# A change to a kernel

A Trainium2 kernel in raw Bass. Each change is traced through the code before it is run; then its result is given, and at the end why.

## The inputs

From the reference program:

~~~python
D_MODEL = 1024
BATCH = 1
SEQ = 1024
DEPTH = 1
SSM_GROUP = 16
SSM_GROUPS = 32
SSM_WIDTH = SSM_GROUP * SSM_GROUPS
SSM_STATE = 64
HEAD_DIM = 64
HEADS_PER_GROUP = 8
ATTN_PATTERNS = ((128, 1), (512, 4), (2048, 16))
N_ATTN_GROUPS = 3
ATTN_WIDTH = HEADS_PER_GROUP * HEAD_DIM
QKV_WIDTH = N_ATTN_GROUPS * ATTN_WIDTH
QBLK = 128
IN_WIDTH = SSM_WIDTH + 3 * QKV_WIDTH + 2 * D_MODEL
SPLIT_POINTS = (SSM_WIDTH, SSM_WIDTH + QKV_WIDTH, SSM_WIDTH + 2 * QKV_WIDTH,
                SSM_WIDTH + 3 * QKV_WIDTH, SSM_WIDTH + 3 * QKV_WIDTH + D_MODEL)
N_EXPERTS = 64
TOP_K = 8
N_EXPERT_GROUPS = 8
TOPK_GROUPS = 4
EXPERT_HIDDEN = 256
SHARED_HIDDEN = 256
ROUTED_SCALE = 2.5
DISPATCH_BLK = 128
LN_EPS = 1e-5
DEEPNORM_ALPHA = (2 * DEPTH) ** 0.25
DEEPNORM_BETA = (8 * DEPTH) ** -0.25
kernel_name = "s5_dilated_attn_gated_moe_deepnorm"
~~~

The reference program's inputs, by name, type and shape:

~~~text
x: float32 [1, 1024, 1024]
w_in: float32 [1, 1024, 7168]
b_in: float32 [1, 7168]
ssm_lam_re: float32 [1, 32, 64]
ssm_lam_im: float32 [1, 32, 64]
ssm_log_dt: float32 [1, 32]
ssm_b_re: float32 [1, 32, 64, 16]
ssm_b_im: float32 [1, 32, 64, 16]
ssm_c_re: float32 [1, 32, 16, 64]
ssm_c_im: float32 [1, 32, 16, 64]
ssm_d: float32 [1, 32, 16]
w_glu: float32 [1, 512, 512]
w_br_ssm: float32 [1, 512, 1024]
w_br_attn: float32 [1, 512, 1024]
w_out: float32 [1, 1024, 1024]
ln1_g: float32 [1, 1024]
ln1_b: float32 [1, 1024]
router_w: float32 [1, 1024, 64]
router_bias: float32 [1, 64]
exp_w_gate: float32 [1, 64, 1024, 256]
exp_w_up: float32 [1, 64, 1024, 256]
exp_w_down: float32 [1, 64, 256, 1024]
sh_w_gate: float32 [1, 1024, 256]
sh_w_up: float32 [1, 1024, 256]
sh_w_down: float32 [1, 256, 1024]
ln2_g: float32 [1, 1024]
ln2_b: float32 [1, 1024]
~~~

## The kernel

This version passes the check below. Parts that the changes do not touch are left out, as marked.

~~~python
from contextlib import ExitStack
import numpy as np
import concourse.bass as bass
from concourse import mybir
F32 = mybir.dt.float32
F32R = mybir.dt.float32r
BF16 = mybir.dt.bfloat16
FP16 = mybir.dt.float16
I32 = mybir.dt.int32
ALU = mybir.AluOpType
ACT = mybir.ActivationFunctionType
AX = mybir.AxisListType
P = 128
D = 1024
L = 1024
KD = D // P
NT = L // P
# ... lines 18 to 49 left out
        self.before, self.n, self.per_turn = self.base + self.n, 0, per_turn
# ... lines 51 to 54 left out
def mm3(eng, out, lh, ll, rh, rl, first, last):
    eng.matmul(out, lh, rh, start=first, stop=False, skip_group_check=True)
    eng.matmul(out, lh, rl, start=False, stop=False, skip_group_check=True)
    return eng.matmul(out, ll, rh, start=False, stop=last, skip_group_check=True)
class Memory:
    def __init__(self, nc, stack):
        self.nc, self.stack, self.sems = nc, stack, []
        stack.callback(self.clear)
    def clear(self):
        if self.sems:
            self.nc.clear_and_free_semaphores(self.sems)
            self.nc.all_engine_barrier()
    def sb(self, name, shape, dt=F32):
        return self.stack.enter_context(self.nc.sbuf_tensor(name, shape, dt))
    def ps(self, name, shape, dt=F32):
        return self.stack.enter_context(self.nc.psum_tensor(name, shape, dt))
    def sem(self, name):
        self.sems.append(self.nc.alloc_semaphore(name))
        return self.sems[-1]
def constants(nc, m):
# ... lines 75 to 82 left out
    def write(pool):
# ... lines 84 to 93 left out
        ch.do(pool.tensor_tensor(odd, odd, near, ALU.subtract))
# ... lines 95 to 109 left out
def s5_parameters(pool, sem, t, out):
# ... lines 111 to 143 left out
    for part in (6.28125, 1.9350051879882812e-3, 3.0199159819e-7):
        ts(b, n, -part, 0.0, ALU.mult, ALU.add)
# ... lines 146 to 167 left out
    for o, x, y, op in ((out["fac_re"], m1, lbi, ALU.add), (out["fac_im"], lbi, m1, ALU.subtract)):
# ... lines 169 to 177 left out
    for j in range(2, T + 1):
        tt(a, pr[:, :, j - 1], lbr, ALU.mult)
        tt(b, pi[:, :, j - 1], lbi, ALU.mult)
        tt(pr[:, :, j], a, b, ALU.subtract)
# ... lines 182 to 191 left out
def mixer_input(nc, m, cst, io, xT_hi, xT_lo, keep, scr):
    with ExitStack() as stack:
# ... lines 194 to 240 left out
        staged, turned, copied_u, copied_w = a.sem("s5_staged"), a.sem("s5_turned"), a.sem("s5_ut"), a.sem("s5_wt")
# ... lines 242 to 253 left out
        def split_hi(act, n):
# ... lines 255 to 257 left out
            act.activation(w_hi[:, n % WR, :], w_raw[:, n % KD, :], ACT.Copy).then_inc(w_hi_made, 1)
        def s5_operators(dve, ch):
# ... lines 260 to 264 left out
            for part, (o, op) in enumerate(((0, ALU.subtract), (1, ALU.add))):
                ch(dve.tensor_tensor(pb[0], b_raw[:, part, :, :], fr, ALU.mult))
                ch.do(dve.tensor_tensor(pb[1], b_raw[:, 1 - part, :, :], fi, ALU.mult))
                ch.do(dve.tensor_tensor(b_bar[:, part, :, :], pb[0], pb[1], op))
# ... lines 269 to 274 left out
            ch.do(dve.tensor_tensor(c_pow[:, 0], pp[0], pp[1], ALU.subtract))
            ch(dve.tensor_tensor(pp[0], cc[0], li, ALU.mult))
            ch.do(dve.tensor_tensor(pp[1], cc[1], lr, ALU.mult))
            ch.do(dve.scalar_tensor_tensor(out=c_pow[:, 1], in0=pp[0], scalar=-1.0, in1=pp[1],
                                           op0=ALU.mult, op1=ALU.subtract))
            ch.sync()
            dve.sem_inc(cpow_ready, 1)
        with nc.Block() as block:
# ... lines 283 to 315 left out
            def _(pe):
# ... lines 317 to 355 left out
                with pe.Fori(0, TURNS) as it:
# ... lines 357 to 361 left out
                    ins.then_inc(turned, 1)
                    pe.wait_ge(k_copied, it)
                    for g in range(4):
                        for part in range(2):
                            rhs = c_pow[:, part, bass.ds(2 * it + g // 2, 1), 0:T, :]
                            ins = pe.matmul(ps_k[0:SSM_C, g, :], b_pad[:, g, part, :],
                                            rhs.rearrange("p o t c -> p (o t c)"),
                                            start=(part == 0), stop=(part == 1))
# ... lines 370 to 373 left out
                    for j in range(2):
                        for part in range(2):
                            for g2 in range(2):
                                ins = pe.matmul(ps_v[64 * g2:64 * g2 + 64, j, part, :],
                                                wt_stage[:, j, part, 64 * g2:64 * g2 + 64],
# ... lines 379 to 382 left out
            def _(act):
# ... lines 384 to 398 left out
                act.activation(lam_rows[:, 2, :].rearrange("a (g n) -> a g n", g=2),
                               dt_rows[:, :].unsqueeze(2).broadcast_to((PAIRS, 2, SSM_N)), ACT.Copy).then_inc(dt_ready, 1)
                act.wait_ge(p_turned, 1)
                act.activation(keep["bias_T"][:, :], ps_x[:, 2, 0:NB_COL], ACT.Copy).then_inc(lam_copied, 1)
                for j in range(3):
                    act.activation(lam_raw[:, j, :], ps_x[:, 3, 32 * j:32 * j + PAIRS], ACT.Copy).then_inc(lam_copied, 1)
                for n in range(2 * NT):
                    act.wait_ge(x_turned, n + 1)
                    s, h = n // 2, n % 2
                    act.activation(xT_hi[:, 4 * h:4 * h + 4, s:L:NT],
                                   ps_x[:, n % 4, :].rearrange("p (k t) -> p k t", k=4), ACT.Copy).then_inc(x_hi_made, 1)
# ... lines 410 to 413 left out
                for j in range(4):
                    act.activation(c_col[:, j // 2, 8 * (j % 2):8 * (j % 2) + 8, :],
                                   ps_x[:, 2, P * j:P * j + P].rearrange("p (a c) -> p a c", c=SSM_C), ACT.Copy).then_inc(p_copied, 1)
                for n in range(WR, 2 * KD):
                    split_hi(act, n)
                with act.Fori(0, TURNS) as it:
                    act.wait_ge(turned, it + 1)
                    act.wait_ge(ut_kept, it)
                    act.wait_ge(v_done, it)
                    act.activation(ut_stage[:, :, :], ps_ut, ACT.Copy).then_inc(copied_u, 1)
                    act.activation(wt_stage[:, :, :, :], ps_wt, ACT.Copy).then_inc(copied_w, 1)
                    act.wait_ge(k_done, it + 1)
                    act.activation(k_resp[:, bass.ds(4 * it, 4), :], ps_k[0:SSM_C, :, :], ACT.Copy).then_inc(k_copied, 1)
            @block.vector
            def _(dve):
                ch = Chain(dve, dve_ch)
                def split_lo(n):
                    dve.wait_ge(w_hi_made, n + 1)
                    dve.tensor_tensor(w_lo[:, n % WR, :], w_raw[:, n % KD, :], w_hi[:, n % WR, :].bitcast(F32),
                                      ALU.subtract).then_inc(w_lo_made, 1)
                for n in range(2 * NT):
                    dve.wait_ge(x_hi_made, n + 1)
                    s, h = n // 2, n % 2
                    dve.tensor_tensor(xT_lo[:, 4 * h:4 * h + 4, s:L:NT], ps_x[:, n % 4, :].rearrange("p (k t) -> p k t", k=4),
                                      xT_hi[:, 4 * h:4 * h + 4, s:L:NT].bitcast(F32), ALU.subtract).then_inc(x_lo_made, 1)
# ... lines 439 to 457 left out
                def stage(it, first=False):
                    if not first:
                        dve.wait_ge(turned, it)
                    for j in range(2):
                        for n, (w, part) in enumerate((("re", 0), ("im", 1), ("re", 1), ("im", 0))):
                            power = par["rpow_" + w][:, bass.ds(2 * it + j, 1), :].rearrange("p o s -> p (o s)")
                            ins = dve.tensor_tensor(w_prod[:, n, j, :].rearrange("p (s c) -> p s c", s=T),
                                                    power.unsqueeze(2).broadcast_to((P, T, SSM_C)),
                                                    b_bar[:, part, bass.ds(2 * it + j, 1), :].broadcast_to((P, T, SSM_C)), ALU.mult)
# ... lines 467 to 470 left out
                    if not first:
                        dve.wait_ge(k_done, it)
                    for g in range(4):
                        for part in range(2):
                            rows = slice(64 * (g % 2), 64 * (g % 2) + 64)
                            ins = dve.tensor_scalar(b_pad[rows, g, part, :],
                                                    b_bar[rows, part, bass.ds(2 * it + g // 2, 1), :].rearrange("p o c -> p (o c)"),
# ... lines 478 to 480 left out
                    dve.tensor_tensor(w_stage[:, :, 0, :], w_prod[:, 0, :, :], w_prod[:, 1, :, :], ALU.subtract)
# ... lines 482 to 486 left out
                stage(0, first=True)
# ... lines 488 to 498 left out
def attention(nc, m, cst, io, xT_hi, xT_lo, keep, scr):
    with ExitStack() as stack:
        a = Memory(nc, stack)
        WR = 4
        NBLK, NU = 8, 16
# ... lines 504 to 511 left out
        nxt = [a.sb(n + "_next", [P, L]) for n in "qk"]
        cur = [a.sb(n + "_cur", [P, L]) for n in "qk"]
# ... lines 514 to 521 left out
        ld_qk = [a.sem("ld_qw"), a.sem("ld_kw")]
        vw_hi_made, vw_lo_made, vw_used, v_evac = a.sem("vw_hi_made"), a.sem("vw_lo_made"), a.sem("vw_used"), a.sem("v_evac")
        qk_hi_made = [a.sem("qw_hi_made"), a.sem("kw_hi_made")]
        qk_lo_made = [a.sem("qw_lo_made"), a.sem("kw_lo_made")]
        proj_done, proj_q_evac, proj_k_evac = a.sem("proj_done"), a.sem("proj_q_evac"), a.sem("proj_k_evac")
        cur_ready = a.sem("cur_ready")
        s_ready, m_ready, p_ready = a.sem("scores_ready"), a.sem("max_ready"), a.sem("probs_ready")
# ... lines 529 to 537 left out
        def has_before(g, blk):
            return (blk > 0, blk >= 4, False)[g]
        def block_before(g, blk):
            return (blk - 1, blk - 4, None)[g]
        def tokens(rows, g, blk, before=False):
            n = 2 * P if before else P
            if g == 0:
                at = P * blk - (P if before else 0)
                return rows[:, at:at + n]
            if g == 1:
                nb, r = divmod(blk, 4)
                at = 512 * nb + r - (512 if before else 0)
                return rows[:, at:at + 4 * (n - 1) + 1:4]
            return rows[:, blk:L:8]
# ... lines 552 to 557 left out
        def sp_store(sp, g, hp, half):
            cols = bass.ds(2 * ROW * hp, 2 * ROW)
# ... lines 560 to 568 left out
        def sp_turn(sp, g, hp, h, ahead):
            for half in range(2):
                if ahead:
# ... lines 572 to 574 left out
                sp.wait_ge(o_evac, NU * h + 8 * (half + 1))
                sp.wait_ge(p_ready, NU * h + 8 * (half + 1))
                sp_store(sp, g, hp, half)
        def act_split(act, which, n):
            act.wait_ge(ld_qk[which], 16 * n)
            act.wait_ge(proj_done, 4 * (n - 1) - (0 if which else 2)) if not (isinstance(n, int) and n == 1) else None
            act.activation(qk_hi[which][:, :, :], qk_raw[which][:, :, :], ACT.Copy).then_inc(qk_hi_made[which], 1)
        def dve_split(dve, which, n):
            dve.wait_ge(qk_hi_made[which], n)
            dve.tensor_tensor(qk_lo[which][:, :, :], qk_raw[which][:, :, :], qk_hi[which][:, :, :].bitcast(F32),
                              ALU.subtract).then_inc(qk_lo_made[which], 1)
        def pe_project(pe, step, h, steps_per=6):
            quarter, part = divmod(step, 4)
            which, half = divmod(quarter, 2)
            if part == 0:
                if half == 0:
                    pe.wait_ge(qk_lo_made[which], h + 1)
                if which == 0:
                    pe.wait_ge(proj_k_evac, 2 * h)
                else:
                    pe.wait_ge(proj_q_evac, 2 * h + half + 1)
            for k in (2 * part, 2 * part + 1):
                ins = mm3(pe, ps_p[:, quarter % 2, :], qk_hi[which][:, k, :], qk_lo[which][:, k, :],
                          xT_hi[:, k, 512 * half:512 * half + 512], xT_lo[:, k, 512 * half:512 * half + 512],
                          k == 0, k == KD - 1)
            if part == 3:
                ins.then_inc(proj_done, 1)
        def dve_q_evac(dve, half, h):
            dve.wait_ge(proj_done, 4 * h + half + 1)
            dve.tensor_scalar(nxt[0][:, 512 * half:512 * half + 512], ps_p[:, half, :],
                              keep["bias_T"][:, bass.ds(C_Q // P + h, 1)], DH ** -0.5, ALU.add, ALU.mult).then_inc(proj_q_evac, 1)
        def dve_k_evac(dve, half, h):
            dve.wait_ge(proj_done, 4 * h + half + 3)
            dve.tensor_scalar(nxt[1][:, 512 * half:512 * half + 512], ps_p[:, half, :],
                              keep["bias_T"][:, bass.ds(C_K // P + h, 1)], 0.0, ALU.add, ALU.add).then_inc(proj_k_evac, 1)
        def pe_turn(pe, g, hp, h, ahead):
            pe.wait_ge(cur_ready, 2 * h + 2)
            for u in range(NU + 2):
                if u < NU:
                    blk, h2 = unit(u)
                    rows = slice(64 * h2, 64 * h2 + 64)
                    before = has_before(g, blk)
                    out = ps_st[:, u % 2, 0:256 if before else P]
                    if u >= 2:
                        pe.wait_ge(p_ready, NU * h + u - 1)
                    mask = cst["mask_pair"][:, :] if g == 2 else cst["mask_band"][:, 0 if before else P:2 * P]
                    pe.matmul(out, identb[:, :], mask, start=True, stop=False, skip_group_check=True)
                    pe.matmul(out, tokens(cur[0][rows, :], g, blk), tokens(cur[1][rows, :], g, blk, before),
                              start=False, stop=True, skip_group_check=True).then_inc(s_ready, 1)
                    if ahead:
                        pe_project(pe, u, h + 1)
                if 1 <= u <= NU:
                    v = u - 1
                    blk, h2 = unit(v)
                    pe.wait_ge(p_ready, NU * h + v + 1)
                    if v >= 2:
                        pe.wait_ge((tc_even, tc_odd)[v % 2], 8 * h + v // 2)
                    for j in range(2 if has_before(g, blk) else 1):
                        ins = pe.transpose(ps_st[:, 2 + v % 2, P * j:P * j + P], probs[:, v % 2, P * j:P * j + P], ident[:, :])
                    ins.then_inc(t_ready, 1)
                if u >= 2:
                    v = u - 2
                    blk, h2 = unit(v)
                    pe.wait_ge((tc_even, tc_odd)[v % 2], 8 * h + v // 2 + 1)
                    pe.wait_ge(o_evac, NU * h + max(0, v - 1))
                    blocks = [block_before(g, blk), blk] if has_before(g, blk) else [blk]
                    for j, kb in enumerate(blocks):
                        ins = pe.matmul(ps_o[:, v % 2, 0:DH], probs_T[:, v % 2, P * j:P * j + P],
                                        v_cur[:, kb, bass.ds(P * hp + DH * h2, DH)],
                                        start=(j == 0), stop=(j == len(blocks) - 1))
                    ins.then_inc(o_ready, 1)
        def dve_turn(dve, g, hp, h, ahead):
            dve.wait_ge(s_ready, NU * h)
            dve.wait_ge(proj_q_evac, 2 * h + 2)
            dve.tensor_copy(cur[0][:, :], nxt[0][:, :]).then_inc(cur_ready, 1)
            for u in range(NU + 2):
                if u < NU:
                    blk, h2 = unit(u)
                    n = 256 if has_before(g, blk) else P
                    if u % 8 == 0:
                        dve.wait_ge(stored[u // 8], 16 * h)
                    dve.wait_ge(s_ready, NU * h + u + 1)
                    dve.tensor_reduce(o_stage[:, blk, ROW * h2 + DH + 1:ROW * h2 + DH + 2], ps_st[:, u % 2, 0:n],
                                      AX.X, ALU.max, negate=True).then_inc(m_ready, 1)
                if 1 <= u <= NU and (u - 1) % 2:
                    v = u - 1
                    n = 256 if has_before(g, unit(v)[0]) else P
                    dve.wait_ge(t_ready, NU * h + v + 1)
                    if v >= 2:
                        dve.wait_ge(o_ready, NU * h + v - 1)
                    dve.tensor_copy(probs_T[:, 1, 0:n], ps_st[:, 3, 0:n]).then_inc(tc_odd, 1)
                if u >= 2:
                    v = u - 2
                    blk, h2 = unit(v)
                    dve.wait_ge(o_ready, NU * h + v + 1)
                    dve.tensor_copy(o_stage[:, blk, ROW * h2:ROW * h2 + DH], ps_o[:, v % 2, 0:DH]).then_inc(o_evac, 1)
                if ahead:
                    if u == 1:
                        dve_split(dve, 1, h + 2)
                    if u == 10:
                        dve_split(dve, 0, h + 3)
                    if u in (4, 8):
                        dve_q_evac(dve, u // 4 - 1, h + 1)
                    if u in (12, 16):
                        dve_k_evac(dve, u // 4 - 3, h + 1)
        def act_turn(act, g, hp, h, ahead):
            act.wait_ge(s_ready, NU * h)
            act.wait_ge(proj_k_evac, 2 * h + 2)
            act.activation(cur[1][:, :], nxt[1][:, :], ACT.Copy).then_inc(cur_ready, 1)
            for u in range(NU + 1):
                if u < NU:
                    blk, h2 = unit(u)
                    n = 256 if has_before(g, blk) else P
                    act.wait_ge(m_ready, NU * h + u + 1)
                    if u >= 2:
                        act.wait_ge(t_ready, NU * h + u - 1)
                    at = ROW * h2 + DH
                    act.activation(probs[:, u % 2, 0:n], ps_st[:, u % 2, 0:n], ACT.Exp,
                                   bias=o_stage[:, blk, at + 1:at + 2],
                                   accum_out=o_stage[:, blk, at:at + 1]).then_inc(p_ready, 1)
                if u >= 1 and (u - 1) % 2 == 0:
                    v = u - 1
                    n = 256 if has_before(g, unit(v)[0]) else P
                    act.wait_ge(t_ready, NU * h + v + 1)
                    if v >= 2:
                        act.wait_ge(o_ready, NU * h + v - 1)
                    act.activation(probs_T[:, 0, 0:n], ps_st[:, 2, 0:n], ACT.Copy).then_inc(tc_even, 1)
                if ahead:
                    if u == 0:
                        act_split(act, 1, h + 2)
                    if u == 9:
                        act_split(act, 0, h + 3)
        def turns(eng, g, turn):
            n = HP if g < NG - 1 else HP - 1
            with eng.Fori(0, n) as hp:
                turn(eng, g, hp, HP * g + hp, True)
            if n < HP:
                turn(eng, g, n, HP * g + n, False)
        with nc.Block() as block:
            @block.sync
            def _(sp):
# ... lines 716 to 721 left out
                for g in range(NG):
                    sp.wait_ge(vw_lo_made, 2 * KD * g + KD)
                    sp_load_v(sp, g, 1)
                    sp.wait_ge(v_evac, 8 * g + 4)
# ... lines 726 to 729 left out
                for half in range(2):
                    sp.wait_ge(stored[half], 16 * NG * HP)
            @block.tensor
            def _(pe):
                for step in range(16):
                    pe_project(pe, step, 0)
                for g in range(NG):
                    for half in range(2):
                        if g or half:
                            pe.wait_ge(v_evac, 8 * g + 4 * half)
                        if g and not half:
                            pe.wait_ge(o_evac, NU * HP * g)
                            pe.wait_ge(tc_odd, 8 * HP * g)
                        for k in range(KD):
                            n = 2 * KD * g + KD * half + k
                            pe.wait_ge(vw_lo_made, n + 1)
                            for blk in range(NBLK):
                                lhs = [tokens(x[:, k, :], g, blk) for x in (xT_hi, xT_lo)]
                                ins = mm3(pe, ps_st[:, blk // 2, 256 * (blk % 2):256 * (blk % 2) + 256], lhs[0], lhs[1],
                                          w_hi[:, n % WR, :], w_lo[:, n % WR, :], k == 0 and blk % 2 == 0, k == KD - 1)
                            ins.then_inc(vw_used, 1)
                    pe.wait_ge(v_evac, 8 * (g + 1))
                    turns(pe, g, pe_turn)
            @block.scalar
            def _(act):
                act_split(act, 0, 1)
                act_split(act, 1, 1)
                act_split(act, 0, 2)
                for g in range(NG):
                    if g:
                        act.wait_ge(v_evac, 8 * g)
                    act.dma_start(bias_v[:, :], b_d[:, C_V + 512 * g:C_V + 512 * g + 512].broadcast_to((P, 512))).then_inc(ld_bv, 16)
                    for n in range(2 * KD * g, 2 * KD * (g + 1)):
                        act.wait_ge(ld_vw, 16 * (n // KD + 1))
                        if n >= WR:
                            act.wait_ge(vw_used, n - WR + 1)
                        act.activation(w_hi[:, n % WR, :], w_raw[:, n % KD, :], ACT.Copy).then_inc(vw_hi_made, 1)
                    turns(act, g, act_turn)
            @block.vector
            def _(dve):
                dve_split(dve, 0, 1)
                dve_split(dve, 1, 1)
                for half in range(2):
                    dve_q_evac(dve, half, 0)
                for half in range(2):
                    dve_k_evac(dve, half, 0)
                dve_split(dve, 0, 2)
                for g in range(NG):
                    for half in range(2):
                        for n in range(2 * KD * g + KD * half, 2 * KD * g + KD * half + KD):
                            dve.wait_ge(vw_hi_made, n + 1)
                            dve.tensor_tensor(w_lo[:, n % WR, :], w_raw[:, n % KD, :], w_hi[:, n % WR, :].bitcast(F32),
                                              ALU.subtract).then_inc(vw_lo_made, 1)
                        dve.wait_ge(vw_used, 2 * KD * g + KD * (half + 1))
                        dve.wait_ge(ld_bv, 16 * (g + 1))
                        bias = bias_v[:, 256 * half:256 * half + 256].unsqueeze(1).broadcast_to((P, 2, 256))
                        for j in range(4):
                            dve.tensor_tensor(v_cur[:, 2 * j:2 * j + 2, 256 * half:256 * half + 256],
                                              ps_st[:, j, :].rearrange("p (b c) -> p b c", b=2), bias, ALU.add).then_inc(v_evac, 1)
                    turns(dve, g, dve_turn)
# ... lines 790 to 805 left out
def branch_outputs(nc, m, cst, io, keep, scr, ya_hi, ya_lo, y_tok):
    with ExitStack() as stack:
# ... lines 808 to 827 left out
        with nc.Block() as block:
# ... lines 829 to 840 left out
            def _(pe):
# ... lines 842 to 851 left out
                for it in range(TURNS):
                    if it >= 2:
                        pe.wait_ge(y_evac, it - 1)
                    for j in range(4):
                        g = 4 * it + j
                        pair, rows = g // 2, slice(64 * (g % 2), 64 * (g % 2) + 64)
                        out = ps_y[:, it % 2, j % 2, P * (j // 2):P * (j // 2) + P]
                        pe.matmul(out, ut[:, P * g:P * g + P], k_op[:, g, :], start=True, stop=False)
                        for part in range(2):
                            ins = pe.matmul(out, st[rows, part, pair, 0:NCH],
                                            c_pow[rows, part, pair, 1:T + 1, :].rearrange("p t c -> p (t c)"),
                                            start=False, stop=(part == 1))
# ... lines 864 to 868 left out
            def _(act):
                for s in range(NT + 2):
# ... lines 871 to 883 left out
                    if s >= 2:
                        n = s - 2
                        act.wait_ge(ya_turned, n + 1)
                        act.activation(ya_hi[:, :, n:L:NT], ps_a[:, n % 2, :].rearrange("p (c t) -> p c t", c=4), ACT.Copy).then_inc(ya_hi_made, 1)
            @block.vector
            def _(dve):
                ch = Chain(dve, dve_sem)
                def weigh(s):
# ... lines 892 to 897 left out
                    dve.tensor_tensor(wts[:, b, 0, :, :], neg, low[:, b, :].unsqueeze(1).broadcast_to((P, NG, NH)),
                                      ALU.subtract).then_inc(shift_ready, 1)
# ... lines 900 to 917 left out
                def split(s):
                    dve.wait_ge(ya_hi_made, s + 1)
                    dve.tensor_tensor(ya_lo[:, :, s:L:NT], ps_a[:, s % 2, :].rearrange("p (c t) -> p c t", c=4),
                                      ya_hi[:, :, s:L:NT].bitcast(F32), ALU.subtract).then_inc(ya_lo_made, 1)
# ... lines 922 to 938 left out
def gated_ssm(nc, m, cst, io, y_tok, y_T, y_hi, y_lo):
    with ExitStack() as stack:
        a = Memory(nc, stack)
        sig = y_tok.rearrange("p s c -> p (s c)").rearrange("p (k t) -> p k t", k=4)
# ... lines 943 to 945 left out
        ps_z = a.ps("ps_z", [P, 2, 512])
        ld, w_hi_made, w_lo_made = a.sem("ld_glu"), a.sem("glu_hi_made"), a.sem("glu_lo_made")
        turned, y_hi_made, y_lo_made = a.sem("glu_turned"), a.sem("glu_y_hi"), a.sem("glu_y_lo")
        z_done, sig_made, y2_made, y2_split = a.sem("glu_z"), a.sem("glu_sig_made"), a.sem("glu_y2_made"), a.sem("glu_y2_split")
        y2_hi_made = a.sem("glu_y2_hi")
        ident = cst["ident"]
        tile = lambda t, s: t[:, :, s:L:NT]
        bank = lambda s: ps[:, s % 4, :].rearrange("p (c t) -> p c t", c=4)
        part = lambda t, n: t[:, n // 2, 512 * (n % 2):512 * (n % 2) + 512]
        with nc.Block() as block:
            @block.sync
            def _(sp):
                sp.dma_start(w_raw[:, :, :], io["w_glu"][0].rearrange("(c p) n -> p c n", p=P)).then_inc(ld, 16)
            @block.tensor
            def _(pe):
                for s in range(NT):
                    if s >= 4:
                        pe.wait_ge(y_lo_made, s - 3)
                    for c in range(4):
                        ins = pe.transpose(ps[:, s % 4, P * c:P * c + P], y_tok[:, s, P * c:P * c + P], ident[:, :])
                    ins.then_inc(turned, 1)
                pe.wait_ge(w_lo_made, 1)
                pe.wait_ge(y_lo_made, NT)
                for n in range(8):
                    if n >= 2:
                        pe.wait_ge(sig_made, n - 1)
                    c, half = n // 2, slice(512 * (n % 2), 512 * (n % 2) + 512)
                    for k in range(4):
                        ins = mm3(pe, ps_z[:, n % 2, :], w_hi[:, k, P * c:P * c + P], w_lo[:, k, P * c:P * c + P],
                                  y_hi[:, k, half], y_lo[:, k, half], k == 0, k == 3)
                    ins.then_inc(z_done, 1)
            @block.scalar
            def _(act):
                act.wait_ge(ld, 16)
                act.activation(w_hi[:, :, :], w_raw[:, :, :], ACT.Copy).then_inc(w_hi_made, 1)
                for s in range(NT):
                    act.wait_ge(turned, s + 1)
                    act.activation(tile(y_hi, s), bank(s), ACT.Copy).then_inc(y_hi_made, 1)
                for n in range(8):
                    act.wait_ge(z_done, n + 1)
                    act.activation(part(sig, n), ps_z[:, n % 2, :], ACT.Sigmoid).then_inc(sig_made, 1)
                act.wait_ge(z_done, 8)
                for n in range(8):
                    act.wait_ge(y2_made, n + 1)
                    act.activation(part(y_hi, n), part(y_T, n), ACT.Copy).then_inc(y2_hi_made, 1)
            @block.vector
            def _(dve):
                for s in range(NT):
                    dve.wait_ge(y_hi_made, s + 1)
                    dve.tensor_copy(tile(y_T, s), bank(s))
                    dve.tensor_tensor(tile(y_lo, s), bank(s), tile(y_hi, s).bitcast(F32), ALU.subtract).then_inc(y_lo_made, 1)
                    if s == 3:
                        dve.wait_ge(w_hi_made, 1)
                        dve.tensor_tensor(w_lo[:, :, :], w_raw[:, :, :], w_hi[:, :, :].bitcast(F32), ALU.subtract).then_inc(w_lo_made, 1)
                dve.wait_ge(y_lo_made, NT)
                for n in range(8):
                    dve.wait_ge(sig_made, n + 1)
                    dve.tensor_tensor(part(y_T, n), part(y_T, n), part(sig, n), ALU.mult).then_inc(y2_made, 1)
                for n in range(8):
                    dve.wait_ge(y2_hi_made, n + 1)
                    dve.tensor_tensor(part(y_lo, n), part(y_T, n), part(y_hi, n).bitcast(F32), ALU.subtract).then_inc(y2_split, 1)
def merge(nc, m, cst, io, xT_hi, xT_lo, y2, ya, keep, merged):
    with ExitStack() as stack:
        a = Memory(nc, stack)
        NAMES = ("gs", "ga", "bs", "ba")
        KS = (KD, KD, 4, 4)
        free = keep["states"][:, :, :, :].rearrange("p r a k -> p (r a k)")
        sig = free[:, 0:2 * L].rearrange("p (w t) -> p w t", w=2)
        raw = [free[:, (2 + w) * L:(3 + w) * L].rearrange("p (k n) -> p k n", k=KD) for w in range(2)]
# ... lines 1015 to 1024 left out
        bias_ready, sig_made, prod_made, out_made = a.sem("m_bias_ready"), [a.sem("m_sig0"), a.sem("m_sig1")], a.sem("m_prod_made"), a.sem("m_out")
# ... lines 1026 to 1030 left out
        half = lambda h: slice(512 * h, 512 * h + 512)
        def split_hi(act, w, n):
            act.wait_ge(ld[w], 16 * n)
            act.activation(hi[w][:, :, :], raw[w][:, :, :], ACT.Copy).then_inc(hi_made[w], 1)
        def split_lo(dve, w, n):
            dve.wait_ge(hi_made[w], n)
            dve.tensor_tensor(lo[w][:, :, :], raw[w][:, :, :], hi[w][:, :, :].bitcast(F32), ALU.subtract).then_inc(lo_made[w], 1)
# ... lines 1038 to 1043 left out
        def pe_turn(pe, j, more):
            for w in range(4):
                pe.wait_ge(lo_made[w], j + 1)
                pe.wait_ge(sig_made[w] if w < 2 else (prod_made, out_made)[w - 2], 2 * j)
# ... lines 1048 to 1052 left out
        def act_turn(act, j, more):
            act.wait_ge(bias_ready, j + 1)
            for w in range(4):
                if w < 2:
                    for h in range(2):
                        act.wait_ge(done[w], 2 * j + h + 1)
                        act.wait_ge(prod_made if w == 0 else added, 2 * j if w == 0 else j)
                        act.activation(sig[:, w, half(h)], ps[:, w, h, :], ACT.Sigmoid, bias=bias[:, w:w + 1]).then_inc(sig_made[w], 1)
# ... lines 1061 to 1063 left out
        def dve_turn(dve, j, more):
            for w in range(2):
                if more:
                    split_lo(dve, w, j + 2)
            whole = merged[:, bass.ds(j, 1), :].rearrange("p o t -> p (o t)")
            out = lambda h: merged[:, bass.ds(j, 1), half(h)].rearrange("p o t -> p (o t)")
            for h in range(2):
                dve.wait_ge(done[2], 2 * j + h + 1)
                dve.wait_ge(sig_made[0], 2 * j + h + 1)
                dve.tensor_tensor(out(h), ps[:, 2, h, :], sig[:, 0, half(h)], ALU.mult).then_inc(prod_made, 1)
            if more:
                split_lo(dve, 2, j + 2)
            for h in range(2):
                dve.wait_ge(done[3], 2 * j + h + 1)
                dve.wait_ge(sig_made[1], 2 * j + h + 1)
                dve.tensor_tensor(sig[:, 1, half(h)], ps[:, 3, h, :], sig[:, 1, half(h)], ALU.mult).then_inc(out_made, 1)
            dve.wait_ge(out_made, 2 * j + 2)
            dve.wait_ge(prod_made, 2 * j + 2)
            dve.tensor_tensor(whole, whole, sig[:, 1, :], ALU.add).then_inc(added, 1)
            if more:
                split_lo(dve, 3, j + 2)
        with nc.Block() as block:
# ... lines 1086 to 1105 left out
            def _(dve):
                for w in range(4):
                    split_lo(dve, w, 1)
                turns(dve, dve_turn)
            @block.gpsimd
            def _(pool):
                with pool.Fori(0, KD) as j:
                    pool.wait_ge(sig_made[0], 2 * j)
                    pool.wait_ge(sig_made[1], 2 * j)
# ... lines 1115 to 1149 left out
def output_projection(nc, m, cst, io, merged, scr):
    with ExitStack() as stack:
# ... lines 1152 to 1164 left out
        with nc.Block() as block:
# ... lines 1166 to 1196 left out
            def _(act):
                for j in range(KD):
                    act.activation(m_hi[:, j, :], merged[:, j, :], ACT.Copy).then_inc(mh, 1)
                    act.wait_ge(ld_w[j % 2], 16 * (j // 2 + 1))
                    act.activation(w_hi[:, j, :], w_raw[:, j % 2, :], ACT.Copy).then_inc(wh, 1)
# ... lines 1202 to 1207 left out
            def _(dve):
                ch = Chain(dve, dve_sem)
                for j in range(KD):
                    dve.wait_ge(mh, j + 1)
                    dve.tensor_tensor(m_lo[:, j, :], merged[:, j, :], m_hi[:, j, :].bitcast(F32), ALU.subtract).then_inc(ml, 1)
                    dve.wait_ge(wh, j + 1)
                    dve.tensor_tensor(w_lo[:, j, :], w_raw[:, j % 2, :], w_hi[:, j, :].bitcast(F32), ALU.subtract).then_inc(wl, 1)
# ... lines 1215 to 1237 left out
def route_and_share(nc, m, cst, io, scr, tab):
    with ExitStack() as stack:
# ... lines 1240 to 1281 left out
        (ld_x0, ld_x1, ld_w, ld_dn, ld_r, ld_b, turned, x_hi_made, x_lo_made, w_hi_made, w_lo_made, zeros_ready, zeros_out,
         r_done, score_ready, mask_ready, pos_done, cnt_done, over_ready, tab_done, gates_ready, gu_done, silu_made, h_made,
         h_hi_made, h_lo_made, dn_done, acc_ready, gates_out, dve_sem, pool_sem, pat_ready, place_done, place_w, d_hi_made) = (
            a.sem("rs_" + n) for n in
            ("ld_x0", "ld_x1", "ld_w", "ld_dn", "ld_r", "ld_b", "turned", "x_hi", "x_lo", "w_hi", "w_lo", "zeros", "zeros_out",
# ... lines 1287 to 1296 left out
        with nc.Block() as block:
            @block.sync
            def _(sp):
                for s in range(NT):
                    if s >= NB:
                        sp.wait_ge(turned, 2 * (s - NB + 1))
# ... lines 1303 to 1314 left out
                for s in range(NT):
                    if s < 2:
                        sp.wait_ge(turned, 2 * NT)
# ... lines 1318 to 1356 left out
            def _(pe):
                for s in range(NT):
                    pe.wait_ge(ld_x[s % NB], 16 * (s // NB + 1))
                    for half in range(2):
# ... lines 1361 to 1365 left out
                        ins.then_inc(turned, 1)
                pe.wait_ge(x_lo_made, 2 * NT)
                pe.wait_ge(w_lo_made, 1)
                for half in range(2):
                    cols = slice(512 * half, 512 * half + 512)
# ... lines 1371 to 1374 left out
                for n in range(4):
# ... lines 1376 to 1380 left out
                    c, half = n // 2, slice(512 * (n % 2), 512 * (n % 2) + 512)
# ... lines 1382 to 1406 left out
                for n, w in ((0, None), (1, base_w)):
                    cols = slice(P * n, P * n + P)
# ... lines 1409 to 1424 left out
            def _(act):
                act.wait_ge(ld_r, 16)
                act.activation(r_hi[:, :, :], r_raw[:, :, :], ACT.Copy).then_inc(w_hi_made, 1)
                for n in range(2 * NT):
                    act.wait_ge(turned, n + 1)
                    s, half = n // 2, n % 2
                    act.activation(xT_hi[:, 4 * half:4 * half + 4, s:L:NT], ps_t[:, n % 2, :].rearrange("p (k t) -> p k t", k=4),
                                   ACT.Copy).then_inc(x_hi_made, 1)
                act.wait_ge(ld_w, 32)
                for w in range(2):
                    act.activation(hi[w][:, :, :], raw[w][:, :, :], ACT.Copy).then_inc(w_hi_made, 1)
                for half in range(2):
                    act.wait_ge(logits_done, half + 1)
                    act.activation(logits_T[:, 512 * half:512 * half + 512], ps_s[0:NE, 2 + half, :], ACT.Copy).then_inc(logits_copied, 1)
                act.wait_ge(r_done, 1)
                act.activation(score[:, :, :], ps_r[:, :, :], ACT.Sigmoid).then_inc(score_ready, 1)
                for n in range(4):
# ... lines 1442 to 1446 left out
                    act.activation(h_hi[:, n // 2, 512 * (n % 2):512 * (n % 2) + 512], h[:, :], ACT.Copy).then_inc(h_hi_made, 1)
                act.wait_ge(ld_dn, 16)
                act.activation(d_hi[:, :, :], d_raw, ACT.Copy).then_inc(w_hi_made, 1)
            @block.vector
            def _(dve):
                ch = Chain(dve, dve_sem)
                tt, ts = dve.tensor_tensor, dve.tensor_scalar
                def split_lo(o, r, hh, n):
                    dve.wait_ge(w_hi_made, n)
                    tt(o[:, :, :], r, hh[:, :, :].bitcast(F32), ALU.subtract).then_inc(w_lo_made, 1)
                split_lo(r_lo, r_raw[:, :, :], r_hi, 1)
                for n in range(2 * NT):
                    dve.wait_ge(x_hi_made, n + 1)
                    s, half = n // 2, n % 2
                    tt(xT_lo[:, 4 * half:4 * half + 4, s:L:NT], ps_t[:, n % 2, :].rearrange("p (k t) -> p k t", k=4),
                       xT_hi[:, 4 * half:4 * half + 4, s:L:NT].bitcast(F32), ALU.subtract).then_inc(x_lo_made, 1)
                for w in range(2):
                    split_lo(lo[w], raw[w][:, :, :], hi[w], w + 2)
                def share(n):
# ... lines 1466 to 1471 left out
                    cols = slice(512 * (n % 2), 512 * (n % 2) + 512)
                    tt(h_lo[:, n // 2, cols], h[:, :], h_hi[:, n // 2, cols].bitcast(F32), ALU.subtract).then_inc(h_lo_made, 1)
# ... lines 1474 to 1548 left out
def experts(nc, m, cst, io, scr, tab):
    with ExitStack() as stack:
# ... lines 1551 to 1582 left out
        (hi_made, lo_made, gu_done, cross_made, summed, silu_made, h_made, turned, xhi_made, xlo_made, y_done, y_evac, patterns,
         sel_ready, sums_done, idx_made, idx_kept, gate_kept, pool_sem, pool_held, dve_sem, dve_idx_sem) = (
            a.sem("ex_" + n) for n in
            ("hi", "lo", "gu", "cross", "summed", "silu", "h", "turned", "xhi", "xlo", "y_done", "y_evac", "patterns",
# ... lines 1587 to 1596 left out
        with nc.Block() as block:
# ... lines 1598 to 1617 left out
            def _(pool):
# ... lines 1619 to 1628 left out
                def gather(n, j, first=False):
                    hold(idx_made, n + 1)
                    if not first:
                        hold(turned, 3 * (n - 1))
# ... lines 1633 to 1655 left out
                for n in range(2):
                    gather(n, n, first=True)
# ... lines 1658 to 1667 left out
            def _(pe):
# ... lines 1669 to 1677 left out
                def turn_rows(j, uses, sums_before):
                    pe.wait_ge(idx_made, sums_before)
                    pe.wait_ge(gathered[j], 32 * uses)
                    for b in range(2):
                        for k in range(4):
                            ins = pe.transpose(ps_t[:, b, P * k:P * k + P], x_main[j][:, 4 * b + k:D:KD], ident[:, :])
                        ins.then_inc(turned, 1)
                    for k in range(KD):
                        ins = pe.transpose(ps_t[:, 2, REST * k:REST * k + REST], x_rest[j][:, k:D:KD], ident[0:REST, 0:REST])
                    ins.then_inc(turned, 1)
                def turn(n, j, ahead1, ahead2, pair):
                    pe.wait_ge(xlo_made, 3 * n + 3)
                    pe.wait_ge(lo_made, 6 * n + 4)
                    for c in range(2):
                        for w in (GATE, UP):
                            if c:
                                pe.wait_ge(summed, 4 * n + w + 1)
                            for k in range(KD):
                                cols = slice(P * c, P * c + P)
# ... lines 1697 to 1708 left out
                    for seg in range(4):
                        tok, rows = (slice(0, P), P) if seg < 2 else (slice(P, CAP), REST)
                        cols = slice(512 * (seg % 2), 512 * (seg % 2) + 512)
# ... lines 1712 to 1727 left out
            def _(act):
                def split_hi(w, j, uses, piece):
                    if piece == 0:
                        act.wait_ge(ld[j][w], 16 * uses)
                    cols = slice(1024 * piece, 1024 * piece + 1024)
                    act.activation(hi[j][w][:, cols], raw[j][w][:, cols], ACT.Copy).then_inc(hi_made, 1)
                def rows_hi(n):
                    for b in range(3):
                        act.wait_ge(turned, 3 * n + b + 1)
# ... lines 1737 to 1740 left out
                        act.activation(out, in_, ACT.Copy).then_inc(xhi_made, 1)
                def turn(n, j, ahead1, ahead2, pair):
                    uses = pair + 1 + j
                    def low_products(g):
                        act.wait_ge(gu_done, 4 * n + g + 1)
                        act.activation(cross[:, g % 2, :], ps_gu[:, g % 2, CAP:2 * CAP], ACT.Copy).then_inc(cross_made, 1)
# ... lines 1747 to 1766 left out
                    for seg in range(4):
# ... lines 1768 to 1770 left out
                        cols = slice(512 * (seg % 2), 512 * (seg % 2) + 512)
                        y, g, rows = (y_main, g_main, P) if seg < 2 else (y_rest, g_rest, REST)
                        act.activation(y[j][:, cols], ps_y[0:rows, seg % 3, :], ACT.Copy, scale=g[j][:, 0:1]).then_inc(y_evac, 1)
# ... lines 1774 to 1785 left out
            def _(dve):
# ... lines 1787 to 1789 left out
                def split_lo(n, w, j, piece):
                    dve.wait_ge(hi_made, 6 * n + 2 * w + piece + 1)
                    cols = slice(1024 * piece, 1024 * piece + 1024)
                    tt(lo[j][w][:, cols], raw[j][w][:, cols], hi[j][w][:, cols].bitcast(F32), ALU.subtract).then_inc(lo_made, 1)
                def rows_lo(n):
                    for b in range(3):
# ... lines 1796 to 1800 left out
                        tt(view(1), in_, view(0).bitcast(F32), ALU.subtract).then_inc(xlo_made, 1)
# ... lines 1802 to 1821 left out
                def hidden(n, c):
# ... lines 1823 to 1826 left out
                    tt(h_lo[:, c, :], h[:, c, :], h_hi[:, c, :].bitcast(F32), ALU.subtract).then_inc(h_made, 1)
# ... lines 1828 to 1907 left out
def hybrid_layer(nc, io, scr, out):
    with ExitStack() as stack:
        m = Memory(nc, stack)
        cst, cst["write"] = constants(nc, m)
        with ExitStack() as mixer:
# ... lines 1913 to 1915 left out
            y_T = merged[:, 0:4, :]
# ... lines 1917 to 1954 left out
~~~

## The check

Each version is built for the chip and then run in the instruction-level simulator with its race detector on. The run must end, and the outputs must be finite and agree with the reference within bounds. A version can fail by a data race, a semaphore race, a deadlock, NaN or inf, wrong values, a read of memory that it has not written, or a refusal by the build. The simulator fills memory that was never written with NaN and refuses most reads of bytes that still belong to an earlier tile.

## Change 1, to the kernel above

~~~diff
--- before.py
+++ after.py
@@ -63,7 +63,6 @@
     def clear(self):
         if self.sems:
             self.nc.clear_and_free_semaphores(self.sems)
-            self.nc.all_engine_barrier()
     def sb(self, name, shape, dt=F32):
         return self.stack.enter_context(self.nc.sbuf_tensor(name, shape, dt))
     def ps(self, name, shape, dt=F32):
~~~

### Trace

1. The diff has one hunk. In `Memory.clear`, the line `self.nc.all_engine_barrier()` after `self.nc.clear_and_free_semaphores(self.sems)` is removed. It touches every semaphore allocated through `m.sem` or `a.sem` in every stage, and, through the missing barrier, every buffer reused between stages. No shape, index, bank or tag changes.

2. When does `clear` run? `Memory.__init__` does `stack.callback(self.clear)`. The callback is registered before any `sbuf_tensor` is entered on that stack, and an ExitStack unwinds last in, first out. So at the end of `with ExitStack() as stack:` the tensors are released first and `clear` runs last. The stage's `with nc.Block() as block:` has already closed by then.

3. What waits go with the removed barrier? Before the change the order was: block end, clear, barrier, next stage. After it: block end, clear, next stage's instructions. The clear is an instruction (or several) on some engine that returns semaphores to zero. The freed numbers become available to the next `alloc_semaphore`.

4. Does the next stage take the same numbers? `mixer_input` allocates `s5_staged`, `s5_turned` and others through `a.sem`; on exit they are freed. `attention` then allocates `ld_qw`, `ld_kw`, `vw_hi_made`, `proj_done` and more. The stages together name well over a hundred semaphores (35 in `route_and_share`'s printed tuple, 22 in `experts`' tuple alone), and the skill gives 256 per NeuronCore. Freed numbers are there to be used again; which number the allocator hands out is not printed.

5. Is the clear ordered with the next stage by something else? One candidate is the end of `nc.Block()`. If the block end joins all engines, that orders the old stage's waits before the clear, but not the clear before the next stage's increments, since the clear comes after the join. The other candidate is a join at the next block's start. The printed code has no such line, and the usual shape of a block is engine programs branching in and joining at the end. The author's explicit barrier directly after the clear fits a clear that needs ordering afterwards.

6. First trip in the attention stage: ACT begins with `act_split(act, 0, 1)`, which does `act.wait_ge(ld_qk[which], 16 * n)`, that is `ld_qw >= 16`. SP issues the loads that raise `ld_qw` by 16. If `ld_qw` holds a number that a mixer semaphore left at, say, 16 or more, ACT on an engine not behind the clear can pass the wait on the stale value, before the weights land. Conversely, an increment from SP may land before the clear and be wiped. The Trainium skill states that engines run their own streams and synchronize only through semaphores, so the clear on one engine orders nothing on the other four.

7. Can issue order on the clearing engine save it? Only that engine's own later instructions stand behind the clear. In `gated_ssm`, SP's first act is `sp.dma_start(w_raw...).then_inc(ld, 16)`, PE's is a transpose with `then_inc(turned, 1)`, with no wait for s = 0 to 3. ACT's is `act.wait_ge(ld, 16)`, DVE's is `dve.wait_ge(y_hi_made, 1)`. Four engines touch the new semaphores at once, so at most one of them can be the clearing engine.

8. Do data accesses lose their order too? SBUF and PSUM of the old stage are reused, for instance `ps_z` and `ps` after `branch_outputs`. A join at block end finishes the engines' compute accesses first, so their data is covered by that join if it exists, and the stage's SP and ACT DMAs by the waits inside the block; the closing of a Block is not printed. Data faults would otherwise follow from waits passed early, such as ACT reading `w_raw` before its load. These come second to the semaphore fault.

9. Is a hang met first? A lost increment, as in PE's `turned` wiped to a lower count, would leave `act.wait_ge(turned, s + 1)` unmet at the end. That requires the clear to land late; with engines leaving the join together the clear takes only a short time, and the race detector reports the unordered clear against an increment or wait regardless of the timing.

10. Could the last stage be the only one where the barrier is idle? After the outermost `m` in `hybrid_layer` nothing follows, so there the removal is harmless. The inner stages that another stage follows are not.

11. Ranking: the first reuse of a freed semaphore after a stage's clear has an increment or wait on another engine that no line orders with the clear. That is a semaphore race, present on every schedule as a missing order; stale data and a hang are only possible consequences. The remaining doubt is whether the block's opening or the clear itself carries a join. The forecast is a failure by semaphore race.

Verdict before the run: it fails with a semaphore race (chance of passing: 14 in 100).

### Result

The version failed with a semaphore race.

~~~text
SemaphoreRace: SP (I-1479) increments semaphore 104:ld_qw from 0 to 16 but is not ordered after Pool (I-1475), which cleared it: on hardware the increment may land before that and be discarded.
~~~

## Why change 1 failed

Another version passed the same check. Against the failing version (the hunks that bear on the fault; 11 others are left out):

~~~diff
--- before.py
+++ after.py
@@ -63,6 +63,7 @@
     def clear(self):
         if self.sems:
             self.nc.clear_and_free_semaphores(self.sems)
+            self.nc.all_engine_barrier()
     def sb(self, name, shape, dt=F32):
         return self.stack.enter_context(self.nc.sbuf_tensor(name, shape, dt))
     def ps(self, name, shape, dt=F32):
~~~

The removed line `self.nc.all_engine_barrier()` was the one printed order between a stage's semaphore clear and the next stage's use of the same semaphores. `clear` runs when a stage's `ExitStack` unwinds and calls `clear_and_free_semaphores(self.sems)`. By the message this clear is on Pool (I-1475). `attention` then allocates `ld_qw` and gets number 104, which Pool had just cleared. SP's first load for it (I-1479) raises it from 0 to 16, and by the message SP is not ordered after Pool's clear. If the load's increment lands before the clear, the 16 is wiped, and `act.wait_ge(ld_qk[which], 16 * n)` in `act_split(act, 0, 1)` may then never be met.

The rule comes from the message: an increment must be ordered after the clear. The skill supplies the ground: engines have their own streams and synchronize only through semaphores.

The repair's printed hunk puts the barrier back, so no engine starts the next stage before Pool's clear is done. That is a cure. The message itself says that on hardware the increment may be discarded; ACT would then likely hang (not run).

The trace in hindsight. Steps 5 and 6 decided it; step 6 named `ld_qw`, SP's increment and the wipe.

Step 6's other case, ACT passing its wait on "a mixer semaphore left at, say, 16 or more", also follows from the missing order, but the run does not show it: the reported event is the increment that may be wiped, with the count at 0 before it.

Step 9's "the race detector reports the unordered clear against an increment or wait regardless of the timing" was a guess, and the message bears it out for an increment. Steps 5 and 8 rested on the unprinted end of `nc.Block()`, and step 4 on the unprinted allocator.

The result settles that the number is reused at once, that Pool clears it, and that no block opening orders SP behind it. The data fault of step 8 stays not run.

To carry over. When a change removes a barrier after semaphores are cleared and freed, find the first increment or wait by another engine on a reused number and ask what else orders it after the clear.
